# A change to a kernel

A Trainium2 kernel in Tile. Each change is traced through the code before it is run; then its result is given, and at the end why.

## The inputs

From the reference program:

~~~python
D_MODEL = 1024
BATCH = 1
SEQ = 256
DEPTH = 2
GRID_W = 64
HEAD_DIM = 64
NA_HEADS = (D_MODEL // 2) // HEAD_DIM
GQA_Q_HEADS = (D_MODEL // 2) // HEAD_DIM
GQA_KV_HEADS = GQA_Q_HEADS // 4
NA_KH_MAX = 8
NA_KW = 16
ROPE_THETA = 10000.0
Q_BLOCK = 128
NA_WIDTH = NA_HEADS * HEAD_DIM
GQA_WIDTH = GQA_Q_HEADS * HEAD_DIM
KV_WIDTH = GQA_KV_HEADS * HEAD_DIM
MIX_WIDTH = NA_WIDTH + GQA_WIDTH
IN_SPLITS = [NA_WIDTH, NA_WIDTH, NA_WIDTH, GQA_WIDTH, KV_WIDTH, KV_WIDTH]
IN_WIDTH = sum(IN_SPLITS)
IN_SPLIT_POINTS = [int(p) for p in np.cumsum(IN_SPLITS)[:-1]]
MEM_LEN = 256
MEM_HEADS = 4
MEM_HEAD_DIM = 128
MEM_WIDTH = MEM_HEADS * MEM_HEAD_DIM
D_FF = ((8 * D_MODEL // 3 + 127) // 128) * 128
CONV_W = 3
EPS = 1e-6
NEG_INF = -1e30
SSD_HEADS = 16
SSD_HEAD_DIM = 64
SSD_WIDTH = SSD_HEADS * SSD_HEAD_DIM
SSD_GROUPS = 4
SSD_STATE = 128
CONV_K = 4
SSD_CHUNK = 128
CONV_DIM = SSD_WIDTH + 2 * SSD_GROUPS * SSD_STATE
ATT_HEADS = 16
ATT_HEAD_DIM = 64
BAND_BLOCK = 128
def setup_inputs(seed=0):
    out = dict(first_inputs(seed))
    for name, value in second_inputs(seed + 1).items():
        if name != "x":
            out[name + "_2"] = value
    return out
def setup_inputs(seed=0):
    import zlib
    import numpy as np
    out = dict(_drawn_inputs(seed))
    spreads = {}
    factors = {'norm_mix': 4.271,
     'gqa_q_norm': 8.0,
     'gqa_k_norm': 8.0,
     'norm_mem_q': 8.0,
     'norm_mem_kv': 7.56,
     'ffn1_norm_2': 4.058,
     'd_skip_2': 37.256,
     'ssd_norm_2': 12.816,
     'q_norm_2': 22.08,
     'k_norm_2': 77.141,
     'ffn2_norm_2': 5.913,
     'conv_b_2': 3.253,
     'dt_bias_2': 2.711,
     'a_log_2': 3.3}
    for name, (base, spread) in spreads.items():
        noise = np.random.default_rng([zlib.crc32(name.encode()), seed]).standard_normal(out[name].shape)
        drawn = base * np.exp(spread * noise) if base else spread * noise
        out[name] = __import__('jax').numpy.asarray(drawn.astype(out[name].dtype))
    for name, factor in factors.items():
        out[name] = (out[name] * factor).astype(out[name].dtype)
    return out
~~~

## The kernel

This version passes the check below. Parts that the changes do not touch are left out, as marked.

~~~python
from contextlib import ExitStack
import numpy as np
import concourse.bass as bass
import concourse.tile as tile
from concourse import mybir
from concourse._compat import with_exitstack
F32 = mybir.dt.float32
F32R = mybir.dt.float32r
I32 = mybir.dt.int32
AF = mybir.ActivationFunctionType
ALU = mybir.AluOpType
AX = mybir.AxisListType
P = 128
S = 256
D = 1024
L = 2
KD = D // P
DFF = 2816
NF = DFF // P
EPS = 1e-6
NEG = -1e30
MAGIC = float(0x5EF74000)
PF = {}
# ... lines 24 to 33 left out
NPF = _n
RB = {}
# ... lines 36 to 41 left out
NRB = _n
CO = {}
# ... lines 44 to 50 left out
NCO = _n
def constants():
    c = np.zeros((P, NCO), np.float32)
    def put(name, a):
        o, w = CO[name]
        c[:, o : o + w] = np.asarray(a, np.float32).reshape(P, w)
# ... lines 57 to 80 left out
    put("naneg", np.tile(np.where(ok, 0.0, NEG), (2, 1)))
    return c
def expand_rpb(rpb):
    rr, c = np.divmod(np.arange(P), 64)
    j = np.arange(6)
    c2 = np.arange(64)
    off = c2[None, :] - c[:, None]
    inside = np.abs(off) <= 15
    col = np.clip(off, -15, 15) + 15
    row = j[None, :] + 5 - rr[:, None]
    g = rpb[:, :, row[:, :, None], col[:, None, :]]
    g = np.where(inside[None, None, :, None, :], g, rpb.dtype.type(0))
    return np.ascontiguousarray(g.transpose(0, 2, 1, 3, 4)).reshape(L, P, 8 * 6 * 64)
def unit(a, spec):
    kind, name, l, r0, c0 = spec
    if kind == "G":
        (ng, nv), (cg, cv) = name, c0
        both = np.stack([a[ng][l][:, cg : cg + P], a[nv][l][:, cv : cv + P]], 1)
        return both.reshape(KD, P, 2 * P).transpose(1, 0, 2).reshape(P, 2048)
    w = a[name][l]
    if kind == "T":
        z = np.zeros((P, 2048), w.dtype)
        z.reshape(P, 2, KD, P)[:, 0, :, :16] = w[:, c0 : c0 + 16].reshape(KD, P, 16).transpose(1, 0, 2)
        return z
    if kind == "W":
        return w[:, c0 : c0 + 256].reshape(8, P, 256).transpose(1, 0, 2).reshape(P, 2048)
    if kind == "M":
        if name == "w_out" and r0 == 512:
            w, r0 = w[512:].reshape(2, 4, 64, -1).transpose(1, 0, 2, 3).reshape(512, -1), 0
        return w[r0 : r0 + 512, c0 : c0 + 512].reshape(4, P, 512).transpose(1, 0, 2).reshape(P, 2048)
    return w[r0 : r0 + 256, :].reshape(2, P, 1024).transpose(1, 0, 2).reshape(P, 2048)
N_UNITS = 306
LOW = 512
LOOK2, RATE2, RATE3 = 2, 1.0, 1.4
ZC, XC, DTC, QC, KC, VC = 0, 1024, 3072, 3088, 4112, 5136
class Ring:
    N = {"w1": (14, 256), "w2": (7, 640), "rb": (2, 256)}
    def __init__(self, pool):
        self.pool = pool
    def tile(self, shape, dt, tag, name, bufs=None):
        n, size = self.N[tag]
        t = self.pool.tile([P, size], dt, tag=tag, name=name, bufs=n)
        k = int(np.prod(shape[1:]))
        t = t[:, :k]
        if len(shape) == 3:
            t = t.rearrange("p (a b) -> p a b", a=shape[1])
        return t
def run(g):
    for _ in g:
        pass
def weave(main, fill, rate, owed=0.0):
    for _ in main:
        owed += rate
        while owed >= 1:
            next(fill, None)
            owed -= 1
def chain(*gens):
    for g in gens:
        yield from g
@with_exitstack
def two_blocks(ctx: ExitStack, tc: tile.TileContext, specs, x, mem, wall, pf, rowb, fin, rpb, cst, out):
    nc = tc.nc
    V, A, G, T = nc.vector, nc.scalar, nc.gpsimd, nc.tensor
    keep = ctx.enter_context(tc.tile_pool(name="keep", bufs=1))
    wp = ctx.enter_context(tc.tile_pool(name="wp", bufs=4))
    big = ctx.enter_context(tc.tile_pool(name="big", bufs=1))
    wk = Ring(ctx.enter_context(tc.tile_pool(name="wk", bufs=1)))
    sm = ctx.enter_context(tc.tile_pool(name="sm", bufs=2))
    psp = ctx.enter_context(tc.tile_pool(name="psp", bufs=8, space=bass.MemoryType.PSUM))
    def ps(name):
        return psp.tile([P, 512], F32, tag="ps", name=name)
    C = keep.tile([P, NCO], F32, name="C")
    PFt = keep.tile([P, L, NPF], F32, name="PFt")
    RBt = keep.tile([P, L, NRB], F32, name="RBt")
    X = big.tile([P, 2, D], F32, tag="x", name="x_in")
    pfs = pf.rearrange("p (l n) -> p l n", l=L)
    def load_x(q, c, n):
        for tt in range(2):
            q.dma_start(X[:, tt, c : c + n], x[0, tt * P : (tt + 1) * P, c : c + n])
    def load_first():
        nc.scalar.dma_start(C[:, :P], cst[:, :P])
        load_x(nc.sync, 0, 256)
        nc.scalar.dma_start(PFt[:, 0, :8], pfs[:, 0, :8])
        load_x(nc.scalar, 256, 256)
        warm = wk.tile([P, 512], F32, tag="w2", name="warm")
        G.memset(warm, 0.0)
        p = ps("warm")
        for _ in range(3):
            T.matmul(p[:, :S], warm[:, :P], warm[:, :S], start=True, stop=True)
    def load_rest():
        nc.sync.dma_start(PFt[:, 0, 8:], pfs[:, 0, 8:])
        nc.sync.dma_start(C[:, P:], cst[:, P:])
        nc.sync.dma_start(RBt, rowb.rearrange("(o l) n -> o l n", o=1).to_broadcast([P, L, NRB]))
        nc.sync.dma_start(PFt[:, 1, :], pfs[:, 1, :])
    def cc(name):
        o, w = CO[name]
        return C[:, o : o + w]
    ident, ones, gt, le = cc("ident"), cc("ones"), cc("gt"), cc("le")
    def pfc(name, l, i=0, n=1):
        o, _ = PF[name]
        return PFt[:, l, o + i : o + i + n]
    def rbc(name, l):
        o, w = RB[name]
        return RBt[:, l, o : o + w]
    gtr = None
    qm = keep.tile([P, 8, S], F32, name="qm")
    rows = [slice(0, 64), slice(64, 128)]
    ahead = {}
    last_load = [None]
    def wunit(kind, name, l, a, b):
        key = (kind, name, l, a, b)
        if key in ahead:
            return ahead.pop(key)
        u = len(specs)
        specs.append((kind, name, l, a, b))
        hi = wp.tile([P, 2048], F32R, tag="hi", name=f"hi{u}", bufs=3)
        lo = wp.tile([P, 2048], F32R, tag="lo", name=f"lo{u}", bufs=3)
        for c in range(1 if kind == "T" else 2):
            s = slice(c * 1024, (c + 1) * 1024)
            raw = wp.tile([P, 1024], F32, tag="raw", name=f"raw{u}_{c}", bufs=4)
            n = 512 if u == 0 else 1024
            for i in range(0, 1024, n):
                q = slice(c * 1024 + i, c * 1024 + i + n)
                last_load[0] = nc.sync.dma_start(raw[:, i : i + n], wall[u, :, q])
                A.activation(hi[:, q], raw[:, i : i + n], AF.Copy)
            for i in range(0, 1024, LOW):
                q = slice(c * 1024 + i, c * 1024 + i + LOW)
                V.tensor_tensor(lo[:, q], raw[:, i : i + LOW], hi[:, q].bitcast(F32), ALU.subtract)
        return hi, lo
    def mm3(o, st, mv, first, last):
        for i, (a, b) in enumerate(((0, 0), (0, 1), (1, 0))):
            T.matmul(o, st[a], mv[b], start=first and i == 0, stop=last and i == 2)
    def cut(pair, lo, hi):
        return [t[:, lo:hi] for t in pair]
    class Features:
        def __init__(self, nm, tag):
            self.t = [[None] * 2 for _ in range(2)]
            self.nm, self.tag = nm, tag
        def half(self, h):
            if self.t[h][0] is None:
                self.t[h] = [big.tile([P, 4, S], F32R, tag=f"{self.tag}{h}{z}", name=f"{self.tag}{h}{z}_{self.nm}") for z in range(2)]
            return self.t[h]
        def k(self, k, tt=None):
            s = slice(None) if tt is None else slice(tt * P, (tt + 1) * P)
            return [t[:, k % 4, s] for t in self.half(k // 4)]
        def four(self, h, tt):
            return [t[:, :, tt * P : (tt + 1) * P] for t in self.half(h)]
    def wcut(wt, k, j):
        return cut(wt, k * 256 + j * P, k * 256 + (j + 1) * P)
    def gen_W(wt, outs, hT):
        for j in range(2):
            for k in range(KD):
                mm3(outs[j], wcut(wt, k, j), hT.k(k), k == 0, k == KD - 1)
                if k % 2:
                    yield
    def gen_W4(wts, outs, hT):
        for k in range(KD):
            for u in range(2):
                for j in range(2):
                    mm3(outs[2 * u + j], wcut(wts[u], k, j), hT.k(k), k == 0, k == KD - 1)
                yield
    def gen_M(name, l, a, b, outs, xT, k0=0, nk=KD):
        for k in range(nk):
            if k % 4 == 0:
                wt = wunit("M", name, l, a + k * P, b)
            for tt, o in outs:
                mm3(o, xT.k(k0 + k, tt), cut(wt, (k % 4) * 512, (k % 4 + 1) * 512), k == 0, k == nk - 1)
                yield
    def steps(g, n):
        for _ in range(n):
            next(g)
    def rsqrt2(h, n, nm):
        yi = sm.tile([P, 32], I32, tag="nwi", name=f"yi_{nm}")
        y = sm.tile([P, 32], F32, tag="nwy", name=f"y_{nm}", bufs=4)
        t = sm.tile([P, 32], F32, tag="nwt", name=f"t_{nm}")
        V.tensor_scalar(yi[:, :n], h.bitcast(I32), 1, None, ALU.logical_shift_right)
        V.tensor_scalar(y[:, :n].bitcast(I32), yi[:, :n], -1.0, MAGIC, ALU.mult, ALU.add)
        for i in range(3):
            V.tensor_tensor(t[:, :n], y[:, :n], y[:, :n], ALU.mult)
            V.tensor_tensor(t[:, :n], t[:, :n], h, ALU.mult)
            V.scalar_tensor_tensor(y[:, :n], t[:, :n], 1.5, y[:, :n], ALU.subtract, ALU.mult, reverse0=True)
        return y[:, :n]
    def row_r(src, nm):
        ss = sm.tile([P, 2, 2], F32, tag="ss", name=f"ss_{nm}")
        for c in range(2):
            for tt in range(2):
                junk = wk.tile([P, 512], F32, tag="w2", name=f"junk_{nm}{tt}{c}")
                A.activation(junk, src[:, tt, c * 512 : (c + 1) * 512], AF.Square, accum_out=ss[:, c, tt : tt + 1])
        h = sm.tile([P, 32], F32, tag="hh", name=f"h_{nm}")
        V.tensor_tensor(h[:, 0:2], ss[:, 0, :], ss[:, 1, :], ALU.add)
        V.tensor_scalar(h[:, 0:2], h[:, 0:2], 0.5 / D, 0.5 * EPS, ALU.mult, ALU.add)
        return rsqrt2(h[:, 0:2], 2, nm)
    def bcast_r(r, nm, rb):
        dg = wk.tile([P, 2, P], F32, tag="w1", name=f"dg_{nm}")
        for tt in range(2):
            V.tensor_scalar(dg[:, tt, :], ident, r[:, tt : tt + 1], None, ALU.mult)
        p = ps(f"rb_ps_{nm}")
        T.matmul(p[:, :S], ones, dg.rearrange("p a b -> p (a b)"), start=True, stop=True)
        A.copy(rb, p[:, :S])
    class Norm:
        def __init__(self, src, gain, nm, tag="hT"):
            self.src, self.gain, self.nm = src, gain, nm
            self.hT = Features(nm, tag)
            self.started = False
        def start(self):
            if not self.started:
                self.tr(0)
        def tr(self, half):
            self.started = True
            hi, lo = self.hT.half(half)
            for kp in range(2 * half, 2 * half + 2):
                p = ps(f"tr_{self.nm}{kp}")
                for j in range(2):
                    k = 2 * kp + j
                    for tt in range(2):
                        T.transpose(p[:, j * S + tt * P : j * S + (tt + 1) * P], self.src[:, tt, k * P : (k + 1) * P], ident)
                for j in range(2):
                    k = 2 * kp + j
                    g = self.gain(k)
                    A.activation(hi[:, k % 4, :], p[:, j * S : (j + 1) * S], AF.Copy, scale=g)
                    V.scalar_tensor_tensor(lo[:, k % 4, :], p[:, j * S : (j + 1) * S], g, hi[:, k % 4, :].bitcast(F32), ALU.mult, ALU.subtract)
        def stats(self):
            self.r = row_r(self.src, self.nm)
        def bc(self):
            self.rb = wk.tile([P, S], F32, tag="rb", name=f"rb_{self.nm}")
            bcast_r(self.r, self.nm, self.rb)
    def b2(ap, n=2):
        return ap.rearrange("p (o m) -> p o m", o=1).to_broadcast([ap.shape[0], n, ap.shape[1]])
    def bl(ap, m):
        return ap.rearrange("p (n o) -> p n o", o=1).to_broadcast([ap.shape[0], ap.shape[1], m])
    def order(later, earlier):
        tc.add_manual_dep(
            later.ins, earlier.ins.name, mybir.DependencyInfo(mybir.DependencyClass.NoSync, mybir.DependencyReason.DATA),
            reason="order")
    def two(ap):
        return ap.rearrange("p (a b) -> p a b", a=2)
    def split(dst, src):
        A.copy(dst[0], src)
        V.tensor_tensor(dst[1], src, dst[0].bitcast(F32), ALU.subtract)
    def residual(tt, c, p, scale=None):
        s = slice(c * 512, (c + 1) * 512)
        if scale is None:
            V.tensor_tensor(X[:, tt, s], p, X[:, tt, s], ALU.add)
        else:
            V.scalar_tensor_tensor(X[:, tt, s], p, scale, X[:, tt, s], ALU.mult, ALU.add)
    class Pair:
        def __init__(self, hs, at, st, nm, n, kts, scores, soft, v, vcol, w):
            self.__dict__.update(hs=hs, at=at, st=st, nm=nm, n=n, kts=kts, scores=scores, soft=soft, v=v, vcol=vcol, w=w, end=None, mate=None, beside=None)
        def S(self):
            n = self.n
            if self.mate is None:
                p = ps(f"s_{self.nm}")
                at = [p[:, b * n : (b + 1) * n] for b in range(2)]
                for b in range(2):
                    self.scores(at[b], b)
                self.pr = [self.soft(at[b], b) for b in range(2)]
                self.divide()
            elif self.mate is not True:
                both = (self, self.mate)
                p = [ps(f"s{b}_{self.nm}") for b in range(2)]
                for j, x in enumerate(both):
                    for b in range(2):
                        x.scores(p[b][:, j * n : (j + 1) * n], b)
                for j, x in enumerate(both):
                    x.pr = [x.soft(p[b][:, j * n : (j + 1) * n], b) for b in range(2)]
                    x.divide()
        def divide(self):
            rd = sm.tile([P, 2], F32, tag="rd", name=f"rd_{self.nm}", bufs=4)
            V.reciprocal(rd, self.den)
            for b in range(2):
                V.tensor_scalar(self.pr[b][:, : self.n], self.pr[b][:, : self.n], rd[:, b : b + 1], None, ALU.mult)
        def T(self):
            p = ps(f"pt_{self.nm}")
            n = self.n
            for b in range(2):
                for kt in range(self.kts):
                    T.transpose(p[:, b * n + kt * P : b * n + (kt + 1) * P], self.pr[b][:, kt * P : (kt + 1) * P], ident)
            self.pt = wk.tile([P, 512], F32, tag="w2", name=f"pts_{self.nm}")
            A.copy(self.pt[:, : 2 * n], p[:, : 2 * n])
        def V(self):
            st, w, n = self.st, self.w, self.n
            if "po" not in st:
                st["po"] = ps(f"po_{self.nm}")
            both = [(b, kt) for b in range(2) for kt in range(self.kts)]
            if w == 64:
                both.sort(key=lambda x: x[1])
            for b, kt in both:
                r, c = (rows[b], self.at) if w == 64 else (slice(0, P), self.at + b)
                T.matmul(st["po"][r, c * P : (c + 1) * P], self.v[:, kt, self.vcol(b) : self.vcol(b) + w],
                         self.pt[:, b * n + kt * P : b * n + (kt + 1) * P], start=kt == 0, stop=kt == self.kts - 1)
    def attention(nm, nheads, tts, mixT, base, group, keys, scores, soft, v, vcol, apart=1, fours=True):
        w = 512 // group
        pairs = []
        for tt in tts:
            for g0 in range(0, nheads, group):
                st = {}
                firsts = [i for i in range(group) if (i // apart) % 2 == 0]
                for n_, a in enumerate(firsts):
                    hs = (g0 + a, g0 + a + apart)
                    den = sm.tile([P, 2], F32, tag="den", name=f"den_{nm}{tt}{g0}{a}", bufs=4)
                    pairs.append(Pair(
                        hs, n_ if w == 64 else a, st, f"{nm}{tt}_{g0 + a}", keys(tt), keys(tt) // P,
                        lambda o, b, hs=hs, tt=tt: scores(o, hs[b], tt),
                        lambda s, b, hs=hs, tt=tt, den=den: soft(s, hs[b], tt, den[:, b : b + 1], f"{nm}{tt}_{hs[b]}"),
                        v, lambda b, hs=hs: vcol(hs[b]), w))
                    pairs[-1].den = den
                    if fours and n_ % 2:
                        pairs[-2].mate, pairs[-1].mate = pairs[-1], True
                def put(st=st, tt=tt, g0=g0):
                    split(mixT.four(base + g0 * w // 512, tt), st["po"].rearrange("p (a b) -> p a b", a=4))
# ... lines 391 to 393 left out
    def pipeline(pairs, look=1, before_v=None, drain=5, lag=2):
        pend = []
        n = len(pairs)
        for i in range(-look, n + 1):
# ... lines 398 to 407 left out
            if i >= 1:
                pairs[i - 1].V()
                if pairs[i - 1].end:
                    pairs[i - 1].end[0]()
                    pend.append((i + lag, lambda k=pairs[i - 1].end[1]: done.add(k)))
                yield
            while pend and pend[0][0] <= i:
# ... lines 415 to 421 left out
    def after(key, g):
        while key not in done:
            yield
        yield from g
    last_exp = [None]
    def softmax(s, bias, den, nm):
        n = s.shape[1]
        mx = sm.tile([P, 1], F32, tag="nmx", name=f"nmx_{nm}", bufs=6)
        pr = wk.tile([P, 256], F32, tag="w1", name=f"pr_{nm}")
        if bias is None:
            V.tensor_reduce(mx, s, AX.X, ALU.max, negate=True)
            A.activation(pr[:, :n], s, AF.Exp, bias=mx, accum_out=den)
        else:
            sb = wk.tile([P, 256], F32, tag="w1", name=f"sb_{nm}")
            V.tensor_tensor_reduce(out=sb[:, :n], in0=s, in1=bias, scale=-1.0, scalar=3e38, op0=ALU.add, op1=ALU.min, accum_out=mx)
            last_exp[0] = A.activation(pr[:, :n], sb[:, :n], AF.Exp, bias=mx, scale=-1.0, accum_out=den)
        return pr
    def mixer1(l, nrm, nx):
        TCS = big.tile([P, 2, 2, 2, 64], F32, tag="tab", name=f"tab{l}")
        for ci, tn in enumerate(("cos", "sin")):
            src = cc(tn).rearrange("p (t n) -> p t n", t=2)
            for qk, (which, sc) in enumerate((("gqa_q_norm", 0.125), ("gqa_k_norm", 1.0))):
                gain = rbc(which, l)
                gs = sm.tile([P, 64], F32, tag="gs", name=f"gs{tn}{qk}{l}")
                if tn == "cos":
                    V.tensor_scalar(gs, gain, sc, 1.0, ALU.mult, ALU.mult)
                else:
                    g4 = gain.rearrange("p (a b c) -> p a b c", a=2, b=2)
                    s4 = gs.rearrange("p (a b c) -> p a b c", a=2, b=2)
                    for hf in range(2):
                        V.tensor_scalar(s4[:, :, hf, :], g4[:, :, 1 - hf, :], sc, 1.0, ALU.mult, ALU.mult)
                V.tensor_tensor(TCS[:, ci, qk], src, b2(gs), ALU.mult)
        A8 = big.tile([P, 2, D], F32, tag="b8a", name=f"A8{l}")
        G8 = big.tile([P, 2, D], F32, tag="b8b", name=f"G8{l}")
# ... lines 456 to 458 left out
        p = [ps(f"gq{l}{tt}") for tt in range(2)]
        g = gen_M("w_in", l, 0, 1536, list(enumerate(p)), nrm.hT)
        nrm.start()
        steps(g, 4)
# ... lines 463 to 466 left out
        for tt in range(2):
            A.activation(gr[:, tt, 0:512], p[tt], AF.Copy, scale=r[:, tt : tt + 1])
        wt = wunit("W", "w_in", l, 0, 2048)
        p = ps(f"gkv{l}")
        for tt in range(2):
            for k in range(KD):
                mm3(p[:, tt * S : (tt + 1) * S], nrm.hT.k(k, tt), cut(wt, k * 256, (k + 1) * 256), k == 0, k == KD - 1)
        for tt in range(2):
            A.activation(gr[:, tt, 512:768], p[:, tt * S : (tt + 1) * S], AF.Copy, scale=r[:, tt : tt + 1])
        nrm.bc()
        rb = nrm.rb
        ssq = sm.tile([P, 2, 10], F32, tag="ssq", name=f"ssq{l}")
        for tt in range(2):
            sq = wk.tile([P, 640], F32, tag="w2", name=f"sq{l}{tt}")
            A.activation(sq, gr[:, tt, 0:640], AF.Square)
            V.tensor_reduce(ssq[:, tt, :], sq.rearrange("p (h d) -> p h d", d=64), AX.X, ALU.add)
        h_ = sm.tile([P, 32], F32, tag="hh", name=f"h_g{l}")
# ... lines 484 to 486 left out
        for tt in range(2):
            qn = wk.tile([P, 640], F32, tag="w2", name=f"qn{l}{tt}")
            V.tensor_tensor(qn.rearrange("p (h d) -> p h d", d=64), gr[:, tt, 0:640].rearrange("p (h d) -> p h d", d=64),
                            bl(f[:, tt * 10 : (tt + 1) * 10], 64), ALU.mult)
            t1 = wk.tile([P, 640], F32, tag="w2", name=f"t1{l}{tt}")
            t2 = wk.tile([P, 640], F32, tag="w2", name=f"t2{l}{tt}")
            def v5(ap, nh):
                return ap.rearrange("p (h a b c) -> p h a b c", h=nh, b=2, c=16)
# ... lines 495 to 508 left out
        for u in range(2):
            p = ps(f"naq{l}{u}")
            run(gen_W(wunit("W", "w_in", l, 0, u * 256), [p[:, 0:S], p[:, S:]], nrm.hT))
            V.scalar_tensor_tensor(qm[:, 2 * u : 2 * u + 2, :], two(p), 0.125, b2(rb), ALU.mult, ALU.mult)
        def turn_gqa():
            pk = ps(f"gkt{l}")
            for tt in range(2):
                t1 = roped[tt]
                pq = ps(f"gqt{l}{tt}")
                for i in range(4):
                    T.transpose(pq[:, i * P : (i + 1) * P], t1[:, i * P : (i + 1) * P], ident)
                T.transpose(pk[:, tt * P : (tt + 1) * P], t1[:, 512:640], ident)
                A.copy(qm[:, 4:8, tt * P : (tt + 1) * P], pq.rearrange("p (a b) -> p a b", a=4))
            A.copy(gkT, pk[:, :S])
        for u in range(2):
            p = ps(f"nak{l}{u}")
            g = gen_W(wunit("W", "w_in", l, 0, 512 + u * 256), [p[:, 0:S], p[:, S:]], nrm.hT)
            if u == 1:
                steps(g, 5)
# ... lines 528 to 530 left out
        for kg in range(2):
            ahead["M", "w_in", l, kg * 512, 1024] = wunit("M", "w_in", l, kg * 512, 1024)
        TB = big.tile([P, 8, 384], F32, tag="b12", name=f"TB{l}")
        order(nc.sync.dma_start(TB, rpb[l].rearrange("p (h n) -> p h n", h=8)), last_load[0])
        def mask_bias(h):
            t = TB[:, h, :].rearrange("p (j c) -> p j c", c=64)
            V.tensor_tensor(t, t, b2(cc("naneg"), 6), ALU.add)
        def values():
            p = [ps(f"nav{l}{tt}") for tt in range(2)]
            yield from gen_M("w_in", l, 0, 1024, list(enumerate(p)), nrm.hT)
            for tt in range(2):
                A.activation(nv[:, tt, :], p[tt], AF.Copy, scale=r[:, tt : tt + 1])
            done.add(f"nv{l}")
        mixT = Features(f"a{l}", "mix")
        def gqa_scores(o, h, tt):
            e = rows[h // 4]
            T.matmul(o, qm[e, 4 + h % 4, tt * P : (tt + 1) * P], gkT[e], start=True, stop=True)
        def na_scores(o, h, tt):
            e = rows[h % 2]
            T.matmul(o, qm[e, h // 2, tt * P : (tt + 1) * P], nkT[e, h // 2, :], start=True, stop=True)
        def na_bias(h, tt):
            return TB[:, h, (2 - 2 * tt) * 64 : (2 - 2 * tt) * 64 + S]
        full = lambda tt: S
        gqa = attention(f"gq{l}", 8, (0, 1), mixT, 1, 8, full, gqa_scores,
                        lambda s, h, tt, den, nm: softmax(s, None, den, nm), gr, lambda h: 640 + (h // 4) * 64, apart=4)
        for h, x in enumerate(gqa):
            x.beside = lambda h=h: mask_bias(h)
        na = attention(f"na{l}", 8, (0, 1), mixT, 0, 8, full, na_scores,
                       lambda s, h, tt, den, nm: softmax(s, na_bias(h, tt), den, nm), nv, lambda h: h * 64)
        units_g = []
        def half_g(tt):
            for c in range(2):
                p = ps(f"wg{l}{c}{tt}")
                if tt == 0:
                    units_g.append(wunit("M", "w_out", l, 512, c * 512))
                for k in range(4):
                    mm3(p, mixT.k(4 + k, tt), cut(units_g[c], k * 512, (k + 1) * 512), k == 0, k == 3)
                    yield
                residual(tt, c, p)
        units = []
        def half_n(tt, c):
            p = ps(f"wn{l}{c}{tt}")
            if tt == 0:
                units.append(wunit("M", "w_out", l, 0, c * 512))
            for k in range(4):
                mm3(p, mixT.k(k, tt), cut(units[c], k * 512, (k + 1) * 512), k == 0, k == 3)
                if k % 2:
                    yield
            residual(tt, c, p)
# ... lines 580 to 589 left out
    r_mem = keep.tile([P, 2], F32, name="r_mem")
    rb_mem = keep.tile([P, S], F32, name="rb_mem")
    def memory1(l, nrm, nx):
        A8 = big.tile([P, 2, D], F32, tag="b8a", name=f"Am{l}")
        M8 = big.tile([P, 2, D], F32, tag="b8c", name=f"M8{l}")
# ... lines 595 to 597 left out
        MEM = big.tile([P, 2, D], F32, tag="b12", name=f"MEM_{l}")
        nc.sync.dma_start(MEM, mem[0].rearrange("(t p) d -> p t d", p=P))
        mn = Norm(MEM, lambda k: pfc("norm_mem_kv", l, k), f"mem{l}", "mix")
        p = [ps(f"mq{l}{j}") for j in range(4)]
        g = gen_W4([wunit("W", "w_mem_q", l, 0, u * 256) for u in range(2)], [a[:, :S] for a in p], nrm.hT)
        nrm.start()
        steps(g, 4)
# ... lines 605 to 617 left out
        for u in range(2):
            p = ps(f"mk{l}{u}")
            run(gen_W(wunit("W", "w_mem_kv", l, 0, u * 256), [p[:, 0:S], p[:, S:]], mn.hT))
            if l == 0 and u == 0:
                bcast_r(r_mem, "mem", rb_mem)
            V.tensor_tensor(mkT[:, 2 * u : 2 * u + 2, :], two(p), b2(rb_mem), ALU.mult)
        def values():
            p = [ps(f"mv{l}{tt}") for tt in range(2)]
            yield from gen_M("w_mem_kv", l, 0, 512, list(enumerate(p)), mn.hT)
            for tt in range(2):
                A.activation(mv[:, tt, :], p[tt], AF.Copy, scale=r_mem[:, tt : tt + 1])
        def scores(o, h, tt):
            T.matmul(o, mq[:, h, tt * P : (tt + 1) * P], mkT[:, h, :], start=True, stop=True)
        vals = values()
        steps(vals, 4)
        mixT = Features(f"m{l}", "mix")
        pairs = attention(f"me{l}", 4, (0, 1), mixT, 0, 4, lambda tt: S, scores,
                          lambda s, h, tt, den, nm: softmax(s, None, den, nm), mv, lambda h: h * P, fours=False)
        units = []
        def half(tt, c):
            p = ps(f"mo{l}{c}{tt}")
            if tt == 0:
                units.append(wunit("M", "w_mem_o", l, 0, c * 512))
            for k in range(4):
                mm3(p, mixT.k(k, tt), cut(units[c], k * 512, (k + 1) * 512), k == 0, k == 3)
                if k % 2:
                    yield
            residual(tt, c, p)
        def ready():
            run(vals)
# ... lines 648 to 655 left out
        run(g)
    def ffn(nrm, nx, names, cols, down_name, l, nm, act, scale, bc_at=2):
        aT = Features(f"f{nm}", "mix")
        acc = []
# ... lines 660 to 666 left out
        def next_unit():
            wt = wunit(*seq.pop(0))
            if seq:
                ahead[seq[0]] = wunit(*seq[0])
            return wt
        def up(f):
            p = ps(f"up{nm}_{f}")
            run(gen_W(next_unit(), [p[:, 0:S], p[:, S:]], hT))
            return f, two(p)
        def up_first():
            p = [ps(f"up{nm}_{f}{z}")[:, :S] for f in range(2) for z in range(2)]
            g = gen_W4([next_unit() for f in range(2)], p, hT)
            nrm.start()
            steps(g, 4)
            nrm.tr(1)
            nrm.stats()
            run(g)
            return [(0, p[0:2]), (1, p[2:4])]
        def finish(f, p):
            split(aT.k(f % 8), act(f, p))
        def down(g):
# ... lines 688 to 690 left out
            for c in range(2):
                for tt in range(2):
# ... lines 693 to 697 left out
                    if g == NF // 2 - 1:
                        residual(tt, c, acc[tt][c], scale)
        held = up_first()
        if bc_at == 2:
# ... lines 702 to 714 left out
    def conv_ffn(l, nrm, nx):
        def act(f, p):
            rb = nrm.rb
            u = wk.tile([P, 2, 259], F32, tag="w2", name=f"ub{l}_{f}")
# ... lines 719 to 726 left out
            for z in range(2):
                ft = f + z * NF
                wc = [pfc("conv_w", l, j * 44 + ft) for j in range(3)]
                t = wk.tile([P, S], F32, tag="w1", name=f"cv{z}_{l}_{f}")
                A.activation(t, u[:, z, 1:257], AF.Identity, bias=pfc("conv_b", l, ft), scale=wc[1])
                V.scalar_tensor_tensor(t, u[:, z, 0:256], wc[0], t, ALU.mult, ALU.add)
                V.scalar_tensor_tensor(t, u[:, z, 2:258], wc[2], t, ALU.mult, ALU.add)
# ... lines 734 to 738 left out
    def swiglu(l, nrm, nx, which, bc_at=2):
        nm = f"{which}{l}"
        def act(f, p):
            rb = nrm.rb
            u = wk.tile([P, 2, S], F32, tag="w2", name=f"u2_{nm}_{f}")
# ... lines 744 to 748 left out
            sg = wk.tile([P, S], F32, tag="w1", name=f"sg_{nm}_{f}")
            A.activation(sg, u[:, 0, :], AF.Silu)
            a = wk.tile([P, S], F32, tag="w1", name=f"a_{nm}_{f}")
# ... lines 752 to 754 left out
    def mixer2(l, nrm, nx):
        nm = f"b{l}"
        kT = big.tile([P, 8, S], F32, tag="b8c", name=f"kT_{nm}")
        vv = big.tile([P, 2, D], F32, tag="b8b", name=f"v_{nm}")
        qg = sm.tile([P, 1], F32, tag="qg", name=f"qg_{nm}")
        V.tensor_scalar(qg, pfc("q_norm_2", l), 0.125, None, ALU.mult)
        def normed(z, c, p):
            ssq = sm.tile([P, 16], F32, tag="ssq2", name=f"ssq_{nm}{z}{c}")
            for tt in range(2):
                sq = wk.tile([P, 512], F32, tag="w2", name=f"sq_{nm}{z}{c}{tt}")
                A.activation(sq, p[tt], AF.Square, scale=nrm.r[:, tt : tt + 1])
                V.tensor_reduce(ssq[:, tt * 8 : (tt + 1) * 8], sq.rearrange("p (h d) -> p h d", d=64), AX.X, ALU.add)
            h_ = sm.tile([P, 32], F32, tag="hh", name=f"h_{nm}{z}{c}")
# ... lines 768 to 771 left out
            for tt in range(2):
                n_ = wk.tile([P, 512], F32, tag="w2", name=f"n_{nm}{z}{tt}{c}")
# ... lines 774 to 777 left out
        def turned(z, c, n_):
            for tt in range(2):
                p = ps(f"qkT{nm}{z}{tt}{c}")
                for i in range(4):
                    T.transpose(p[:, i * P : (i + 1) * P], n_[tt][:, i * P : (i + 1) * P], ident)
                p3 = p.rearrange("p (a b) -> p a b", a=4)
                ts_ = slice(tt * P, (tt + 1) * P)
                if z == 0:
                    A.activation(qm[:, 4 * c : 4 * c + 4, ts_], p3, AF.Copy, scale=qg)
                else:
                    A.activation(kT[:, 4 * c : 4 * c + 4, ts_], p3, AF.Copy, scale=pfc("k_norm_2", l))
        pend = []
        for z, col in enumerate((QC, KC)):
# ... lines 791 to 805 left out
        for c in range(2):
            p = [ps(f"v{nm}{c}{tt}") for tt in range(2)]
            run(gen_M("w_in_2", l, 0, VC + c * 512, list(enumerate(p)), hT))
            for tt in range(2):
                A.activation(vv[:, tt, c * 512 : (c + 1) * 512], p[tt], AF.Copy, scale=r[:, tt : tt + 1])
            if pend:
                turned(*pend.pop(0))
            if c == 0:
                pd = ps(f"dt{nm}")
                wt = wunit("T", "w_in_2", l, 0, DTC)
                for k in range(KD):
                    mm3(pd[:, :S], cut(wt, k * P, (k + 1) * P), hT.k(k), k == 0, k == KD - 1)
                df = wk.tile([P, S], F32, tag="w1", name=f"df_{nm}")[:16]
# ... lines 819 to 822 left out
        for tt in range(2):
            T.transpose(pd[:, tt * 16 : (tt + 1) * 16], df[:, tt * P : (tt + 1) * P], ident[:16, :16])
        def st(tag, n=32, bufs=1):
            return sm.tile([P, n], F32, tag=tag, name=f"{tag}_{nm}", bufs=bufs)
        dx, ax, e_, z_, w_, dt, adt = (st(f"dt{i}") for i in range(7))
        V.tensor_tensor(two(dx), two(pd[:, :32]), b2(rbc("dt_bias_2", l)), ALU.add)
        adh = sm.tile([P, 32], F32R, tag="adh", name=f"adh_{nm}", bufs=1)
# ... lines 830 to 849 left out
        def scores(o, h, tt):
            e = rows[h % 2]
            T.matmul(o, qm[e, h // 2, tt * P : (tt + 1) * P], kT[e, h // 2, : P * (tt + 1)], start=True, stop=True)
        def soft(s, h, tt, den, nm_):
            n = P * (tt + 1)
            return softmax(s, dlog[:, P * tt : P * tt + n], den, nm_)
        mixT = Features(nm, "mix")
        pairs = attention(f"d{nm}", 16, (0, 1), mixT, 0, 8, lambda tt: P * (tt + 1), scores, soft, vv, lambda h: h * 64)
        xs3 = big.tile([P, 3, D], F32, tag="b12", name=f"xs_{nm}")
        xs, xd0 = xs3[:, 0:2, :], xs3[:, 2, :]
        BC = big.tile([P, 8, S], F32, tag="b8a", name=f"BC_{nm}")
        late = []
        def conv():
            for n, u in enumerate((4, 5, 6, 7, 0, 1, 2, 3)):
# ... lines 864 to 870 left out
                p = ps(f"xb{nm}{u}")
                g = gen_W(wunit("W", "w_in_2", l, 0, XC + u * 256), [p[:, 0:S], p[:, S:]], hT)
                for i, _ in enumerate(g):
                    if i == 7 and late:
                        late.pop(0)()
                    yield
                cb = wk.tile([P, 2, 259], F32, tag="w2", name=f"cb{nm}_{u}")
# ... lines 878 to 880 left out
                for j in range(2):
                    ft = 2 * u + j
                    wc = [pfc("conv_w_2", l, i * 16 + ft) for i in range(4)]
                    t = BC[:, ft - 8, :] if u >= 4 else wk.tile([P, S], F32, tag="w1", name=f"xc_{nm}_{ft}")
                    A.activation(t, cb[:, j, 3:259], AF.Identity, bias=pfc("conv_b_2", l, ft), scale=wc[3])
                    for i in range(3):
                        V.scalar_tensor_tensor(t, cb[:, j, i : i + 256], wc[i], t, ALU.mult, ALU.add)
                    ts.append(t)
                def turn(u=u, ts=ts):
                    pt = ps(f"xsT{nm}{u}")
                    for j in range(2):
                        for tt in range(2):
                            T.transpose(pt[:, tt * S + j * P : tt * S + (j + 1) * P], ts[j][:, tt * P : (tt + 1) * P], ident)
                    A.copy(xs[:, :, u * 256 : (u + 1) * 256], two(pt))
# ... lines 895 to 899 left out
        def h16(ap):
            return ap.rearrange("p (h d) -> p h d", h=16)
        for i in range(2):
            order(A.activation(BC[:, 4 * i : 4 * i + 4, :], BC[:, 4 * i : 4 * i + 4, :], AF.Silu), last_exp[0])
        zs = big.tile([P, 2, D], F32, tag="b8c", name=f"zs_{nm}")
        wo = {}
        def gate_proj():
            for c in range(2):
                p = [ps(f"z{nm}{c}{tt}") for tt in range(2)]
                yield from gen_M("w_in_2", l, 0, ZC + c * 512, list(enumerate(p)), hT)
                for tt in range(2):
                    A.activation(zs[:, tt, c * 512 : (c + 1) * 512], p[tt], AF.Copy, scale=r[:, tt : tt + 1])
        def out_part(xT, row, h, first, last, mid=None):
            for c in range(2):
                wt = wunit("M", "w_out_2", l, row + h * 512, c * 512)
                for tt in range(2):
                    if (c, tt) not in wo:
# ... lines 917 to 919 left out
                    for k in range(4):
                        mm3(wo[c, tt], xT.k(4 * h + k, tt), cut(wt, k * 512, (k + 1) * 512), first and k == 0, last and k == 3)
                        yield
                    if last:
                        residual(tt, c, wo[c, tt])
        xdt = big.tile([P, 2, D], F32, tag="b8b", name=f"xdt_{nm}")
        cb3 = big.tile([P, 3, 4, P], F32, tag="b6", name=f"cb_{nm}")
# ... lines 927 to 929 left out
        def turn_y(q):
            hi, lo = yT.half(q)
            for kp in range(2):
                p = ps(f"yT{nm}{q}{kp}")
# ... lines 934 to 937 left out
                for j in range(2):
                    g = pfc("ssd_norm_2", l, 4 * q + 2 * kp + j)
                    d = [t[:, 2 * kp + j, :] for t in (hi, lo)]
                    A.activation(d[0], p[:, j * S : (j + 1) * S], AF.Copy, scale=g)
                    V.scalar_tensor_tensor(d[1], p[:, j * S : (j + 1) * S], g, d[0].bitcast(F32), ALU.mult, ALU.subtract)
        def ssd():
# ... lines 944 to 948 left out
            def times_dt(tt):
                V.tensor_tensor(h16(xdt[:, tt, :]), h16(xs[:, tt, :]), bl(dt[:, tt * 16 : (tt + 1) * 16], 64), ALU.mult)
            def times_d(tt):
                V.tensor_tensor(h16(xs[:, tt, :]), h16(xs[:, tt, :]), bl(rbc("d_skip_2", l), 64), ALU.mult)
# ... lines 953 to 961 left out
            def decay(g, c):
                ar = [wk.tile([P, 4, P], F32R, tag="w2", name=f"ar{z}_{nm}{c}{g}") for z in range(2)]
                p = ps(f"sg{nm}{c}{g}")
                for z, a in enumerate((adh.bitcast(F32), adl)):
                    V.tensor_tensor(ar[z], b2(le, 4), bl(a[:, c * 16 + 4 * g : c * 16 + 4 * g + 4], P), ALU.mult)
                    T.matmul(p, gtr, ar[z].rearrange("p a b -> p (a b)"), start=z == 0, stop=z == 1)
                lm = wk.tile([P, 4, P], F32, tag="w2", name=f"lm_{nm}{c}{g}")
                last_exp[0] = A.activation(lm.rearrange("p a b -> p (a b)"), p, AF.Exp)
                V.tensor_tensor(lm, lm, b2(cbm[:, c, g, :], 4), ALU.mult)
                return lm
            def across(q):
                s = slice(q * 512, (q + 1) * 512)
                p = ps(f"yo{nm}{q}")
                for g_ in range(2 * q, 2 * q + 2):
                    T.matmul(p[:, (g_ % 2) * 256 : (g_ % 2 + 1) * 256], cbx[:, g_, :], xd0[:, g_ * 256 : (g_ + 1) * 256], start=True, stop=True)
                t = wk.tile([P, 512], F32, tag="w2", name=f"yo_{nm}{q}")
                V.tensor_tensor(t.rearrange("p (h d) -> p h d", h=8), p.rearrange("p (h d) -> p h d", h=8),
                                bl(dec[:, 16 + 8 * q : 24 + 8 * q], 64), ALU.mult)
                V.tensor_tensor(xs[:, 1, s], xs[:, 1, s], t, ALU.add)
# ... lines 981 to 995 left out
                yield
                q = g // 2
                if (c, q) not in yp:
                    yp[c, q] = ps(f"y{nm}{c}{q}")
                for j in range(4):
                    h = 4 * g + j
                    T.matmul(yp[c, q][:, (h % 8) * 64 : (h % 8 + 1) * 64], lms[g, c][:, j, :], xdt[:, c, h * 64 : (h + 1) * 64], start=True, stop=True)
                yield
                if g % 2:
                    s = slice(q * 512, (q + 1) * 512)
                    V.tensor_tensor(y[:, c, s], yp[c, q], xs[:, c, s], ALU.add)
        def gate(q):
            ssg = sm.tile([P, 2, 2], F32, tag="ssg", name=f"ssg_{nm}{q}")
            s = slice(q * 512, (q + 1) * 512)
            for c in range(2):
                order(A.activation(zs[:, c, s], zs[:, c, s], AF.Silu), last_exp[0])
                V.tensor_tensor(y[:, c, s], y[:, c, s], zs[:, c, s], ALU.mult)
                for g_ in range(2):
                    junk = wk.tile([P, 512], F32, tag="w2", name=f"junk_{nm}{c}{q}{g_}")
                    o = q * 512 + g_ * 256
                    A.activation(junk[:, :256], y[:, c, o : o + 256], AF.Square, accum_out=ssg[:, c, g_ : g_ + 1])
            h_ = sm.tile([P, 32], F32, tag="hh", name=f"h_y{nm}{q}")
            V.tensor_scalar(two(h_[:, 0:4]), ssg, 0.5 / 256, 0.5 * EPS, ALU.mult, ALU.add)
            fy = rsqrt2(h_[:, 0:4], 4, f"y{nm}{q}")
            for c in range(2):
                y3 = y[:, c, s].rearrange("p (g d) -> p g d", g=2)
                V.tensor_tensor(y3, y3, bl(fy[:, 2 * c : 2 * c + 2], 256), ALU.mult)
        fill = chain(gate_proj(), out_part(mixT, 1024, 0, True, False))
        weave(ssd(), fill, RATE3)
        run(fill)
        gate(0)
        gate(1)
        g = out_part(mixT, 1024, 1, False, False)
        steps(g, 10)
        turn_y(0)
        run(g)
        g = out_part(yT, 0, 0, False, False)
        steps(g, 8)
        turn_y(1)
        run(g)
        run(out_part(yT, 0, 1, False, True, lambda: nx.tr(0)))
    def norm_of(name, l, nm):
        return Norm(X, lambda k: pfc(name, l, k), nm)
    class Final(Norm):
        def tr(self, half):
            if half == 0:
                self.gf = sm.tile([P, KD], F32, tag="gf", name="gf", bufs=1)
                V.tensor_tensor(self.gf, pfc("norm_final", 0, 0, KD), pfc("ffn1_norm_2", 0, 0, KD), ALU.mult)
                self.gain = lambda k: self.gf[:, k : k + 1]
            super().tr(half)
        def stats(self):
            FIN = big.tile([P, D], F32, tag="b6", name="FIN")
            nc.sync.dma_start(FIN, fin.rearrange("(o n) -> o n", o=1).to_broadcast([P, D]))
            r1 = row_r(X, "fin")
            for tt in range(2):
                V.scalar_tensor_tensor(X[:, tt, :], X[:, tt, :], r1[:, tt : tt + 1], FIN, ALU.mult, ALU.mult)
            super().stats()
            V.tensor_tensor(self.r, self.r, r1, ALU.mult)
    load_first()
    first = norm_of("norm_mix", 0, "a0")
    first.start()
    ahead[("M", "w_in", 0, 0, 1536)] = wunit("M", "w_in", 0, 0, 1536)
    load_x(nc.sync, 512, 512)
    ahead[("M", "w_in", 0, 512, 1536)] = wunit("M", "w_in", 0, 512, 1536)
    load_rest()
    gtr = keep.tile([P, P], F32R, name="gtr")
    A.copy(gtr, gt)
    plan = []
    for l in range(L):
        plan.append((mixer1, l, norm_of("norm_mix", l, f"a{l}") if l else first, ()))
        plan.append((memory1, l, norm_of("norm_mem_q", l, f"m{l}"), ()))
        plan.append((conv_ffn, l, norm_of("norm_ffn", l, f"f{l}"), ()))
    for l in range(L):
        first = Final(X, None, "s10") if l == 0 else norm_of("ffn1_norm_2", l, f"s1{l}")
        plan.append((swiglu, l, first, ("ffn1", 4 if l == 0 else 2)))
        plan.append((mixer2, l, norm_of("mix_norm_2", l, f"b{l}"), ()))
        plan.append((swiglu, l, norm_of("ffn2_norm_2", l, f"s2{l}"), ("ffn2",)))
    for i, (phase, l, nrm, more) in enumerate(plan):
        phase(l, nrm, plan[i + 1][2] if i + 1 < len(plan) else None, *more)
    for c in range(2):
        for tt in range(2):
            nc.sync.dma_start(out[0, tt * P : (tt + 1) * P, c * 512 : (c + 1) * 512], X[:, tt, c * 512 : (c + 1) * 512])
def _feature_tiles(a):
    return a.reshape(-1, P).T
def kernel(**inputs):
    import concourse.bacc as bacc
    from concourse.bass_utils import run_bass_kernel_spmd as run
    a = {k: np.asarray(v) for k, v in inputs.items()}
    pf = np.empty((P, L, NPF), np.float32)
    rowb = np.empty((L, NRB), np.float32)
    for l in range(L):
        for name, (o, w) in PF.items():
            v = a[name] if name == "norm_final" else a[name][l]
            if name in ("q_norm_2", "k_norm_2"):
                pf[:, l, o] = np.concatenate([v, v])
            elif name in ("conv_w", "conv_w_2"):
                n = v.shape[1] // P
                for i in range(v.shape[0]):
                    pf[:, l, o + i * n : o + (i + 1) * n] = _feature_tiles(v[i])
            else:
                pf[:, l, o : o + w] = _feature_tiles(v)
        for name, (o, w) in RB.items():
            rowb[l, o : o + w] = a[name][l]
    nc = bacc.Bacc("TRN2", target_bir_lowering=False, num_devices=1)
    arrays = {
        "x": a["x"], "mem": a["mem"], "wall": None, "pf": pf.reshape(P, L * NPF), "rowb": rowb,
        "fin": a["norm_final"], "rpb": expand_rpb(a["na_rpb"]), "cst": constants(),
    }
    args = []
    for name, v in arrays.items():
        shape = (N_UNITS, P, 2048) if v is None else v.shape
        args.append(nc.dram_tensor(f"in_{name}", shape, F32, kind="ExternalInput").ap())
    out = nc.dram_tensor("out_0", (1, S, D), F32, kind="ExternalOutput").ap()
    specs = []
    with tile.TileContext(nc) as tc:
        with tc.manual_schedule(engines={mybir.EngineType.PE}):
            two_blocks(tc, specs, *args, out)
    assert len(specs) == N_UNITS, len(specs)
    wall = np.empty((N_UNITS, P, 2048), np.float32)
    for u, spec in enumerate(specs):
        wall[u] = unit(a, spec)
    arrays["wall"] = wall
# ... lines 1118 to 1120 left out
~~~

## The check

Each version is built for the chip and then run in the instruction-level simulator with its race detector on. The run must end, and the outputs must be finite and agree with the reference within bounds. A version can fail by a data race, a semaphore race, a deadlock, NaN or inf, wrong values, a read of memory that it has not written, or a refusal by the build. The simulator fills memory that was never written with NaN and refuses most reads of bytes that still belong to an earlier tile. Tile gives a tile its slot at its first write; tiles of one tag take their slots in the order in which the code first writes them, while other ready work may be reordered; a deadlock over slots is found when the kernel is built.

## Change 1, to the kernel above

~~~diff
--- before.py
+++ after.py
@@ -161,9 +161,9 @@
         nc.scalar.dma_start(C[:, :P], cst[:, :P])
         load_x(nc.sync, 0, 256)
         nc.scalar.dma_start(PFt[:, 0, :8], pfs[:, 0, :8])
-        load_x(nc.scalar, 256, 256)
         warm = wk.tile([P, 512], F32, tag="w2", name="warm")
         G.memset(warm, 0.0)
+        A.activation(warm[:, 256:], warm[:, 256:], AF.Square)
         p = ps("warm")
         for _ in range(3):
             T.matmul(p[:, :S], warm[:, :P], warm[:, :S], start=True, stop=True)
@@ -187,7 +187,7 @@
     rows = [slice(0, 64), slice(64, 128)]
     ahead = {}
     last_load = [None]
-    def wunit(kind, name, l, a, b):
+    def wunit(kind, name, l, a, b, between=None):
         key = (kind, name, l, a, b)
         if key in ahead:
             return ahead.pop(key)
@@ -202,6 +202,9 @@
             for i in range(0, 1024, n):
                 q = slice(c * 1024 + i, c * 1024 + i + n)
                 last_load[0] = nc.sync.dma_start(raw[:, i : i + n], wall[u, :, q])
+                if between:
+                    between()
+                    between = None
                 A.activation(hi[:, q], raw[:, i : i + n], AF.Copy)
             for i in range(0, 1024, LOW):
                 q = slice(c * 1024 + i, c * 1024 + i + LOW)
@@ -260,12 +263,14 @@
             V.tensor_tensor(t[:, :n], t[:, :n], h, ALU.mult)
             V.scalar_tensor_tensor(y[:, :n], t[:, :n], 1.5, y[:, :n], ALU.subtract, ALU.mult, reverse0=True)
         return y[:, :n]
-    def row_r(src, nm):
+    def row_r(src, nm, behind=None):
         ss = sm.tile([P, 2, 2], F32, tag="ss", name=f"ss_{nm}")
         for c in range(2):
             for tt in range(2):
                 junk = wk.tile([P, 512], F32, tag="w2", name=f"junk_{nm}{tt}{c}")
-                A.activation(junk, src[:, tt, c * 512 : (c + 1) * 512], AF.Square, accum_out=ss[:, c, tt : tt + 1])
+                a = A.activation(junk, src[:, tt, c * 512 : (c + 1) * 512], AF.Square, accum_out=ss[:, c, tt : tt + 1])
+                if behind:
+                    order(a, behind)
         h = sm.tile([P, 32], F32, tag="hh", name=f"h_{nm}")
         V.tensor_tensor(h[:, 0:2], ss[:, 0, :], ss[:, 1, :], ALU.add)
         V.tensor_scalar(h[:, 0:2], h[:, 0:2], 0.5 / D, 0.5 * EPS, ALU.mult, ALU.add)
@@ -282,6 +287,7 @@
             self.src, self.gain, self.nm = src, gain, nm
             self.hT = Features(nm, tag)
             self.started = False
+            self.behind = None
         def start(self):
             if not self.started:
                 self.tr(0)
@@ -297,10 +303,10 @@
                 for j in range(2):
                     k = 2 * kp + j
                     g = self.gain(k)
-                    A.activation(hi[:, k % 4, :], p[:, j * S : (j + 1) * S], AF.Copy, scale=g)
+                    self.last = A.activation(hi[:, k % 4, :], p[:, j * S : (j + 1) * S], AF.Copy, scale=g)
                     V.scalar_tensor_tensor(lo[:, k % 4, :], p[:, j * S : (j + 1) * S], g, hi[:, k % 4, :].bitcast(F32), ALU.mult, ALU.subtract)
         def stats(self):
-            self.r = row_r(self.src, self.nm)
+            self.r = row_r(self.src, self.nm, self.behind)
         def bc(self):
             self.rb = wk.tile([P, S], F32, tag="rb", name=f"rb_{self.nm}")
             bcast_r(self.r, self.nm, self.rb)
@@ -1054,7 +1060,8 @@
     load_first()
     first = norm_of("norm_mix", 0, "a0")
     first.start()
-    ahead[("M", "w_in", 0, 0, 1536)] = wunit("M", "w_in", 0, 0, 1536)
+    first.behind = first.last
+    ahead[("M", "w_in", 0, 0, 1536)] = wunit("M", "w_in", 0, 0, 1536, lambda: load_x(nc.sync, 256, 256))
     load_x(nc.sync, 512, 512)
     ahead[("M", "w_in", 0, 512, 1536)] = wunit("M", "w_in", 0, 512, 1536)
     load_rest()
~~~

### Trace

1. The hunks in order.
 - `load_first`: removes `load_x(nc.scalar, 256, 256)`, the write of `X[:, 0:2, 256:512]`, and adds an in-place Square on `warm[:, 256:]` (tag "w2", 512 fp32 columns).
 - `wunit`: gains `between=None`.
 - `wunit` loop: calls `between()` once, after the first `dma_start` into `raw` and before the `hi` activation.
 - `row_r`: gains `behind`; each of the four Square activations gets `order(a, behind)`.
 - `Norm.__init__`: `self.behind = None`.
 - `tr`: stores the `hi` activation as `self.last`.
 - `stats`: passes `self.behind`.
 - Start of the program: `first.behind = first.last` after `first.start()`, and the first `wunit` gets `lambda: load_x(nc.sync, 256, 256)`.

2. Added Square. Who writes `warm[:, 256:]` before it reads? `G.memset(warm, 0.0)` covers all 512 columns on 128 partitions, and it stands one line earlier. Tile orders the ScalarE instruction behind the GpSimd one through the tile's access history. The operands are SBUF fp32 for input and output, which ScalarE may read and write. Zero squared is zero. The three matmuls read `warm[:, :P]` and `warm[:, :S]`, columns 0 to 255, disjoint from 256 to 511. The tile is freed only after all its accessors, the Square included, so the next "w2" tile in that slot waits for it. The neighbours on ScalarE are the two DMA issues for `C[:, :P]` and `PFt[:, 0, :8]`, which share no bytes with it. This place is clean.

3. `between` inside `wunit`. How often does it run? For key ("M","w_in",0,0,1536) `ahead` is empty, so the body is entered with u = 0. `n = 512`, and the trips are c=0 with i=0 and i=512, then c=1 with i=0 and i=512. At c=0, i=0 the DMA into `raw[:, 0:512]` is traced, then `load_x` issues two DMAs, and `between = None` follows. The other three trips skip it. `between` is a parameter, so the assignment is to a local that exists. `last_load[0]` still holds the `raw` DMA, because `load_x` does not touch it. `specs` grows by one as before, so the `N_UNITS` assertion is unaffected. Calls without the argument behave as before.

4. `order(a, behind)`. Is each operand of the right sort? `order` uses `later.ins` and `earlier.ins`, and the existing call `order(A.activation(...), last_exp[0])` already takes activation results in both places. `first.behind` is captured after `tr(0)`, so a later `tr(1)` overwriting `self.last` does not move it. Both ends are ScalarE instructions, and `behind` was traced before the `row_r` of `first`, so the added edge points backwards in the program and by itself closes no cycle. `Final.stats` calls `row_r(X, "fin")` with None, and `super().stats()` passes its own `self.behind`, which is None, so no edge is made there.

5. The moved load. Who reads `X[:, :, 256:512]`, and when? The program order after the change is:
 - `load_first()`: `load_x(nc.sync, 0, 256)` writes `X[:, 0, 0:256]` and `X[:, 1, 0:256]`. No other X write remains in it.
 - `first = norm_of("norm_mix", 0, "a0")`: builds `Norm(X, ...)`; no access.
 - `first.start()`: `started` is False, so `self.tr(0)` runs.
 - `wunit(..., lambda: load_x(nc.sync, 256, 256))`: writes columns 256 to 511.
 - `load_x(nc.sync, 512, 512)`: writes columns 512 to 1023.

6. `tr(0)` by hand. `for kp in range(2 * half, 2 * half + 2)` with half = 0 gives kp = 0, 1, and `k = 2 * kp + j`.
 - kp=0, j=0: k=0, reads `X[:, tt, 0:128]` for tt = 0, 1. Written.
 - kp=0, j=1: k=1, reads columns 128 to 255. Written.
 - kp=1, j=0: k=2, reads columns 256 to 383. No traced instruction has written them.
 - kp=1, j=1: k=3, reads columns 384 to 511. Not written either.
 Four of the eight transposes therefore read columns whose load is traced only in the next `wunit` call.

7. Could scheduling put the DMA ahead of those transposes? Tile builds its dependencies from the access history in the order in which the code traces the instructions. At the trace of `T.transpose(..., self.src[:, tt, 256:384], ident)` the history has no writer of these columns, so the read gets no data edge from the later DMA. When the DMA is traced, it meets an earlier reader of the same bytes, and the edge made is write-after-read: the DMA waits for the transpose. The moved load therefore cannot supply these reads on any schedule. PE is also scheduled manually, in code order.

8. Could the bytes hold something else valid? X is the one tile made with tag "x" in pool `big`, which has one slot. Its first write is the load of columns 0 to 255, and that gives it a slot, but columns 256 to 511 have had no write since the start of the kernel. No earlier tile of that tag left data, and stale data would not be the input in any case. The simulator holds NaN there.

9. Is the read merely harmless? The transpose result goes into `p`, then `hi[:, k % 4, :]` for k%4 = 2 and 3 is written by `A.activation(... AF.Copy, scale=g)`, and `lo` by the subtraction. `first.hT` feeds `gen_M("w_in", 0, 0, 1536, ...)` and every other projection of the first mixer, with `start()` skipped later because `started` is True. Omitted lines of mixer1 may call `tr(1)`, which covers k = 4 to 7; nothing printed repeats `tr(0)`.

10. Does the stats path make it worse? `row_r` reads all of X, but it is traced after both later loads, so it sees written data. The fault stays in `tr(0)`.

11. Space and waits. No pool or tile size changes, and the removed DMA took along only its own dependency with the k = 2 and 3 transposes, which is exactly the one missing. The partly omitted `memory1`, `ffn`, `conv` and others do not bear on this point, because the read and the late write both stand in printed lines.

12. Weighing. One certain fault was found: `first.start()` transposes `X[:, tt, 256:512]` before the callback's `load_x(nc.sync, 256, 256)` exists in the program. It is met near the very start, on every schedule. The race detector has no unordered pair here, since the DMA is ordered after the readers. The immediate event is a read of never-written memory. The forecast is a failure by the unwritten read, with NaN as the second way it might be reported.

Verdict before the run: it reads memory that it has not written, or goes out of bounds (chance of passing: 3 in 100).

### Result

The version produced NaN or inf.

~~~text
NonfiniteError: tr_a01_104 has 32768 nan elements, 100%
~~~

## Trying a fix

Step 6 found this fault. `tr_a01` is the kp = 1 tile of norm "a0"; 32768 is 128 × 256, one `p[:, j * S : (j + 1) * S]` operand, all NaN. The repair must trace the moved load before `tr(0)`, so both belong inside the callback.

~~~diff
--- before.py
+++ after.py
@@ -1060,7 +1060,9 @@
     load_first()
     first = norm_of("norm_mix", 0, "a0")
-    first.start()
+    def load_and_start():
+        load_x(nc.sync, 256, 256)
+        first.start()
+    ahead[("M", "w_in", 0, 0, 1536)] = wunit("M", "w_in", 0, 0, 1536, load_and_start)
     first.behind = first.last
-    ahead[("M", "w_in", 0, 0, 1536)] = wunit("M", "w_in", 0, 0, 1536, lambda: load_x(nc.sync, 256, 256))
     load_x(nc.sync, 512, 512)
     ahead[("M", "w_in", 0, 512, 1536)] = wunit("M", "w_in", 0, 512, 1536)
~~~

The callback traces both writes of columns 256 to 511 before the eight transposes, so each read gets its data edge, and the load stays behind the first `raw` DMA. `first.last` exists once `wunit` returns, before `stats` uses it. The norm and weight tiles have different tags, and the unit count is unchanged. The remaining risk is a cycle through the new ordering edges with a ring slot in left-out lines; that seems small. Chance of passing: 93 in 100.

The patched version passed the check.

The run confirms the placement: with the load and `first.start()` both in the callback, the check passes, though the patched version was not run on a chip. The patch cures the fault, because the k = 2 and 3 transposes now depend on the moved load. The data edge alone did not require both calls to be inside the callback: `first.start()` placed after this `wunit` call would also be traced after the load (not run). It adds no ordering edge beyond that data dependency and gives up no part of the change. The Square and the `order` edges passed together with it; no run tested either alone.

## Why change 1 failed

A read gets data edges only from writes traced before it; that rule comes from Tile's dependency tracking and the traced order of this code. In the passing kernel `load_x(nc.scalar, 256, 256)` in `load_first` protected the transposes, since it was traced before `first.start()`. By the code, a chip would also transpose whatever bytes X held before its load and give wrong results (not run).

The trace in hindsight. The real cause was reached, but the kind of report was ranked wrongly. Steps 6 and 7 decided it, and both hold. Step 12 is false in "a failure by the unwritten read, with NaN as the second way it might be reported": the run reported NaN. Step 8 had already stated that the simulator holds NaN there. The pass of the patched version shows the Square, the callback and the `order` edges acceptable together to the simulator, once the start is traced after the load. The finding rested on printed lines.

To carry over. When a load is moved into a callback or a later call, list every read of its columns that is traced between the old place and the new one; Tile does not make such a read wait for that load, and in the simulator never-written bytes may surface as NaN in the first result made from them.
